# A change to a kernel

A Trainium2 kernel in Tile. Each change is traced through the code before it is run; then its result is given, and at the end why.

## The inputs

From the reference program:

~~~python
D_MODEL = 1024
BATCH = 1
SEQ = 256
DEPTH = 2
DEC_BATCH = 8
DEC_SEQ = 4
PAST_LEN = 1024
PAGE_SIZE = 128
HEAD_DIM = 64
MIX_WIDTH = D_MODEL
SGU_WIDTH = MIX_WIDTH // 4
SGU_GROUPS = 4
SGU_GROUP_DIM = SGU_WIDTH // SGU_GROUPS
ATT_WIDTH = MIX_WIDTH - SGU_WIDTH
N_ATT_HEADS = ATT_WIDTH // HEAD_DIM
DIL_PATTERNS = ((128, 1), (512, 4), (2048, 16))
HEADS_PER_PATTERN = N_ATT_HEADS // len(DIL_PATTERNS)
ROT_DIM = HEAD_DIM // 4
ROPE_THETA = 500000.0
CHUNK = 128
QBLOCK = 128
N_MEM = 256
MEM_HEADS = 4
MEM_HEAD_DIM = D_MODEL // MEM_HEADS
D_FF = 4 * D_MODEL
IN_COLS = 3 * ATT_WIDTH + 2 * SGU_WIDTH
DEEPNORM_ALPHA = (2 * DEPTH) ** 0.25
DEEPNORM_BETA = (8 * DEPTH) ** -0.25
LN_EPS = 1e-5
NEG = -1e30
kernel_name = 'hymba_style_dilated_attn_chunk_sgu_deepnorm_step'
_first_inputs = setup_inputs
_narrow_inputs = setup_inputs
~~~

The reference program's inputs, by name, type and shape:

~~~text
x_prompt: float32 [1, 256, 1024]
x_sample: float32 [8, 4, 1024]
cache_kv_w128: float32 [2, 8, 128, 2, 4, 64]
cache_kv_w512: float32 [2, 8, 512, 2, 4, 64]
cache_kv_w2048: float32 [2, 8, 1024, 2, 4, 64]
cache_mem_kv: float32 [2, 8, 256, 2, 4, 256]
mem_prompt: float32 [1, 256, 1024]
w_in: float32 [2, 1024, 2816]
sgu_ln_g: float32 [2, 256]
sgu_ln_b: float32 [2, 256]
w_spatial: float32 [2, 4, 128, 128]
b_spatial: float32 [2, 4, 128]
w_mix_out: float32 [2, 1024, 1024]
ln1_g: float32 [2, 1024]
ln1_b: float32 [2, 1024]
w_xq: float32 [2, 1024, 1024]
w_xkv: float32 [2, 1024, 2048]
w_xo: float32 [2, 1024, 1024]
ln2_g: float32 [2, 1024]
ln2_b: float32 [2, 1024]
w_up: float32 [2, 1024, 4096]
w_down: float32 [2, 4096, 1024]
ln3_g: float32 [2, 1024]
ln3_b: float32 [2, 1024]
~~~

## The kernel

This version passes the check below. Parts that the changes do not touch are left out, as marked.

~~~python
from contextlib import ExitStack
import numpy as np
import concourse.bass as bass
import concourse.tile as tile
from concourse import mybir
from concourse.bass_utils import run_bass_kernel_spmd
F32 = mybir.dt.float32
F32R = mybir.dt.float32r
AF = mybir.ActivationFunctionType
ALU = mybir.AluOpType
AX = mybir.AxisListType
D = 1024
SEQ = 256
NB = 8
NT = 4
NS = NB * NT
TOK = SEQ + NS
DEPTH = 2
PAST = 1024
KT = 8
ATT = 768
ALPHA = (2 * DEPTH) ** 0.25
EPS = 1e-5
NEG = -1e30
EXP_LN = "natural_log_exp_and_others"
FOLDED = 2
SPLIT_AHEAD = 300
GELU_C = float(np.sqrt(2.0 / np.pi))
C_ID, C_ONE, C_MQ, C_MD, C_BD, C_RC, C_RS, C_RP, C_END = 0, 128, 256, 1024, 1440, 1472, 1760, 2048, 2080
def constants():
    c = np.zeros((128, C_END), np.float32)
    c[:, C_ID:C_ID + 128] = np.eye(128)
    c[:, C_ONE:C_ONE + 128] = 1.0 / D
    dist = 128 + np.arange(128)[:, None] - np.arange(256)[None, :]
    for g, (win, dil) in enumerate(((128, 1), (512, 4), (2048, 16))):
        ok = (dist >= 0) & (dist <= win) & (dist % dil == 0)
        c[:, C_MQ + 256 * g:C_MQ + 256 * (g + 1)] = np.where(ok, 0.0, NEG)
    r = np.arange(128)
    t, b = r // 32, (r % 32) // 4
    c[:, C_MD:C_MD + 128] = np.where(np.arange(128)[None, :] >= t[:, None], 0.0, NEG)
    n = np.arange(32)
    nb, nt = n // 4, n % 4
    same = nb[None, :] == b[:, None]
# ... lines 44 to 47 left out
    pos = np.concatenate([np.arange(SEQ), PAST + np.tile(np.arange(NT), NB)]).astype(np.float32)
# ... lines 49 to 60 left out
    def __getattr__(self, name):
        return self
    def __call__(self, *a, **k):
        return self
    def __getitem__(self, i):
        return self
    def __enter__(self):
        return self
    def __exit__(self, *a):
        return False
class Stream:
    def __init__(self, pool, nc, tag, shape, bufs, order, source, recording):
        self.pool, self.nc, self.tag, self.shape, self.bufs = pool, nc, tag, shape, bufs
        self.order, self.source, self.recording = order, source, recording
        self.issued, self.pos, self.tiles = 0, 0, {}
    def issue(self, n=1):
        if self.recording:
            return
        while n and self.issued < min(len(self.order), max(self.pos - 1, 0) + self.bufs):
            t = self.pool.tile(self.shape, F32, name=self.tag, tag=self.tag, bufs=self.bufs)
            for dst, src in self.source(t, self.order[self.issued]):
                self.nc.sync.dma_start(out=dst, in_=src)
            self.tiles[self.issued] = t
            self.issued += 1
            n -= 1
    def request(self, key, ahead):
        i = self.pos
        self.pos += 1
        if self.recording:
            self.order.append(key)
            return self.pool.tile(self.shape, F32)
        assert self.order[i] == key
        self.issue(max(i + 1 - self.issued, ahead))
        return self.tiles.pop(i)
class Tasks:
    def __init__(self):
        self.now = 0.0
        self.flags = {}
        self.bg = []
    def flag(self, name, latency=1200.0):
        self.flags[name] = self.now + latency
    def add(self, gen, prio=5, wait=None, delay=0.0):
        self.bg.append([prio, wait if wait else self.now + delay, gen])
        self.bg.sort(key=lambda e: e[0])
    def ready(self, e):
        return self.flags.get(e[1], 1e18) if isinstance(e[1], str) else e[1]
# ... lines 107 to 126 left out
    def run(self, main, rate, until=None):
        credit = 0.0
        for cost in main:
            credit = min(credit + cost * rate, 4000.0)
            while credit > 0:
                r = self.step()
                if r is None:
                    break
                credit -= r
            if until is not None and until in self.flags:
                break
    def drain(self):
        while self.bg:
            self.step(True)
def build(ctx, tc, I, O, worder, corder, recording):
    nc = tc.nc
    V, S, G, T = nc.vector, nc.scalar, nc.gpsimd, nc.tensor
    sb = ctx.enter_context(tc.tile_pool(name="sb", bufs=1))
    pp = ctx.enter_context(tc.tile_pool(name="pp", bufs=1, space=bass.MemoryType.PSUM))
    def slot(shape, dt=F32, name="slot"):
        return sb.tile(shape, dt, name=name, tag="slot", bufs=8)
    def etile(name="e", w=TOK):
        return sb.tile([128, w], F32, name=name, tag="e", bufs=6)
    def ptile(w, name="p3"):
        return sb.tile([128, w], F32, name=name, tag="p3", bufs=3)
    def small(w, name="sm"):
        return sb.tile([128, w], F32, name=name, tag="small", bufs=12)
    def lnt(name):
        return sb.tile([128, TOK], F32, name=name, tag="ln" + name)
    def stg(name="stg"):
        return sb.tile([128, 512], F32, name=name, tag="stg", bufs=2)
    def acc(name="acc"):
        return pp.tile([128, 512], F32, name=name, tag="acc", bufs=3)
    def tr(name="tr"):
        return pp.tile([128, 512], F32, name=name, tag="tr", bufs=3)
    def dec(name="dec"):
        return pp.tile([128, 512], F32, name=name, tag="dec", bufs=2)
    def wsrc(t, key):
        name, l, k0, c0 = key
        return [(t, I[name][l, k0:k0 + 1024, c0:c0 + 256].rearrange("(k p) n -> p k n", p=128))]
    def csrc(t, key):
        name, l, i, kv = key
# ... lines 169 to 172 left out
        dst = t.rearrange("p (t c) -> p t c", t=4)
# ... lines 174 to 190 left out
    W = Weights()
    W.parts = {}
    def split_to(j):
        while W.done <= min(j, 2 * len(worder) - 1):
# ... lines 195 to 199 left out
            h = sb.tile([128, KT, 128], F32R, name="wh", tag="wh", bufs=3)
            lo = sb.tile([128, KT, 128], F32R, name="wl", tag="wl", bufs=3)
            with tc.high_priority(offset=SPLIT_AHEAD):
                S.activation(h, raw, AF.Copy)
                V.tensor_sub(lo, raw, h.bitcast(F32))
            W.parts[k] = (h, lo)
            W.done += 1
    def weights(key):
        i = W.pos
        W.pos += 1
        if recording:
            if i % 2 == 0:
                worder.append(key)
            return nc, nc
        split_to(i + 2)
        return W.parts.pop(i)
    def mm3(ps, wt, H, L, k, first, last):
        wh, wl = wt
        T.matmul(ps, wh[:, k], H[:, k], start=first, stop=False)
        T.matmul(ps, wh[:, k], L[:, k], start=False, stop=False)
        T.matmul(ps, wl[:, k], H[:, k], start=False, stop=last)
    def linear(name, l, k0, tiles, H, L, N, evac, norm=None, folded=0):
        for i, c in enumerate(tiles):
            if i == 1 and folded:
                for _ in norm.todo:
                    pass
            h, lo, cols = (norm.H, norm.L, TOK + 2) if i < folded else (H, L, N)
            for a in range(2):
                wt = weights((name, l, k0, 256 * c))
                p = acc()
                for k in range(KT):
                    mm3(p[:, :cols], wt, h, lo, k, k == 0, k == KT - 1)
                tasks.now += 24 * (cols * 0.4167 + 3)
                if i < folded:
                    evac(2 * c + a, *norm.fold(p))
                else:
                    evac(2 * c + a, p[:, :N], None)
                yield 24 * (cols * 0.4167 + 3)
    const = sb.tile([128, C_END], F32, name="const")
    nc.sync.dma_start(out=const[:, 0:C_MQ], in_=I["const"][:, 0:C_MQ])
    ident = const[:, C_ID:C_ID + 128]
    ones = const[:, C_ONE:C_ONE + 128]
    mq = const[:, C_MQ:C_MQ + 768].rearrange("p (g k) -> p g k", g=3)
# ... lines 243 to 254 left out
    lnr = sb.tile([96, 128], F32, name="lnr")
# ... lines 256 to 260 left out
    zq = sb.tile([128, 2304], F32, name="zq")
    zp = [sb.tile([128, 1184], F32, name=f"zp{i}") for i in range(2)]
    z2 = sb.tile([128, 640], F32, name="z2")
    zn = sb.tile([128, 2, 128], F32, name="zn")
# ... lines 265 to 269 left out
    def diag(z, base, outer, n_outer, inner, n_inner, last=1):
        v = z[:, base:base + outer * n_outer] if base + outer * n_outer <= z.shape[1] else None
        assert v is not None
        v = v.rearrange("p (i r) -> p i r", r=outer)[:, :, 0:inner * n_inner]
        return v.rearrange("p i (j s) -> p i j s", s=inner)[:, :, :, 0:last]
    if recording:
        diag = lambda *a: nc
    xres = sb.tile([128, KT, TOK], F32, name="xres")
# ... lines 278 to 280 left out
        ps = tr()
# ... lines 282 to 288 left out
    lnp = sb.tile([128, 96], F32, name="lnp")
    def norm_parameters():
        p0 = tr()
        T.transpose(p0[:, 0:96], lnr[0:96, :], ident[0:96, 0:96])
        S.copy(lnp, p0[:, 0:96])
        yield 110, 0
    def lncol(j, a, l, n):
        c = 32 * j + 16 * a + 8 * l + n
        return lnp[:, c:c + 1]
    def scaled_input():
        for n in range(KT):
            G.tensor_add(xres[:, n], xH[:, n].bitcast(F32), xL[:, n].bitcast(F32))
            G.tensor_scalar(xres[:, n], xres[:, n], ALPHA, None, op0=ALU.mult)
            yield 0, 2000
    tasks.add(scaled_input(), 6, delay=10000)
    tasks.add(norm_parameters(), 6, delay=30000)
    class LN:
        def __init__(self, j, l, fold=True):
            self.s, self.q, self.c = lnt("s"), lnt("q"), lnt("c")
            self.done, self.centered = [], False
            self.sums = []
            self.j, self.l = j, l
            self.H = None
            self.folds = fold
        def fold_input(self, n):
            if self.H is None:
                self.H = slot([128, KT, TOK + 2], F32R, name="fH")
                self.L = slot([128, KT, TOK + 2], F32R, name="fL")
                gb = lnp[:, 32 * self.j:32 * self.j + 32].rearrange("p (a l n) -> p n a l", a=2, l=2)[:, :, :, self.l]
                S.activation(self.H[:, :, TOK:], gb, AF.Copy)
                V.tensor_sub(self.L[:, :, TOK:], gb, self.H[:, :, TOK:].bitcast(F32))
            g = lncol(self.j, 0, self.l, n)
            S.activation(self.H[:, n, :TOK], xres[:, n], AF.Copy, scale=g)
            V.scalar_tensor_tensor(out=self.L[:, n, :TOK], in0=xres[:, n], scalar=g,
                                   in1=self.H[:, n, :TOK].bitcast(F32), op0=ALU.mult, op1=ALU.subtract)
        def fold(self, ps):
            w = small(2, "fw")
            V.tensor_copy(w, ps[:, TOK:TOK + 2])
            e = etile("fy")
            V.scalar_tensor_tensor(out=e, in0=self.s, scalar=w[:, 0:1], in1=ps[:, :TOK],
                                   op0=ALU.mult, op1=ALU.subtract)
            V.scalar_tensor_tensor(out=e, in0=e, scalar=-1.0, in1=self.q, op0=ALU.mult, op1=ALU.mult)
            return e, w[:, 1:2]
        def sums_of(self, n):
# ... lines 333 to 341 left out
            elif len(self.sums) > 2:
                eng = V if n == 7 else G
                eng.tensor_add(self.s, self.s, xres[:, n])
                eng.tensor_add(self.q, self.q, e)
        def add(self, n, ps, bias):
            V.tensor_add(xres[:, n], xres[:, n], ps)
            if self.centered:
                self.shift()
                self.sums_of(n)
            else:
                self.done.append(n)
            if n == 1:
                G.tensor_add(self.s, xres[:, 0], xres[:, 1])
                tasks.add(self.center(), 0, delay=1500)
        def center(self):
            pc = tr()
            T.matmul(pc[:, :TOK], ones, self.s, start=True, stop=True)
            S.activation(self.c, pc[:, :TOK], AF.Copy, scale=4.0)
            self.centered = True
            for k in self.done:
                V.tensor_sub(xres[:, k], xres[:, k], self.c)
                self.sums_of(k)
            self.next = self.done[-1] + 1
            self.shift()
            yield 500, 0
        def shift(self):
            if self.next < KT:
                k = self.next
                G.tensor_sub(xres[:, k], xres[:, k], self.c)
                self.next += 1
        def stats(self):
            pd, pq = tr(), tr()
            T.matmul(pd[:, :TOK], ones, self.s, start=True, stop=True)
            T.matmul(pq[:, :TOK], ones, self.q, start=True, stop=True)
            m2, rstd = self.c, self.q
            S.activation(self.s, pd[:, :TOK], AF.Copy)
            S.activation(m2, pd[:, :TOK], AF.Square)
            V.scalar_tensor_tensor(out=m2, in0=pq[:, :TOK], scalar=EPS, in1=m2, op0=ALU.add, op1=ALU.subtract)
            S.activation(m2, m2, AF.Ln)
            S.activation(rstd, m2, AF.Exp, scale=-0.5)
        def apply(self, H, L=None, last=False):
            j, l, y = self.j, self.l, {}
            for i in range(KT + 2):
                if i < KT:
                    y[i] = etile("y")
                    (V if i in (0, 1, 4) else G).tensor_sub(y[i], xres[:, i], self.s)
                n = i - 1
                if 0 <= n < KT:
                    V.scalar_tensor_tensor(out=y[n], in0=y[n], scalar=lncol(j, 0, l, n), in1=self.q,
                                           op0=ALU.mult, op1=ALU.mult)
                    if H is not None:
                        S.activation(H[:, n], y[n], AF.Identity, bias=lncol(j, 1, l, n))
                n = i - 2
                if n >= 0 and not last:
                    if L is not None:
                        V.scalar_tensor_tensor(out=L[:, n], in0=y[n], scalar=lncol(j, 1, l, n),
                                               in1=H[:, n].bitcast(F32), op0=ALU.add, op1=ALU.subtract)
                    G.tensor_scalar(xres[:, n], y[n], lncol(j, 1, l, n), ALPHA, op0=ALU.add, op1=ALU.mult)
                yield 0, 900
    def gelu2(dst, ps):
        e = etile("ge")
        S.activation(e, ps, AF.Square)
        V.tensor_scalar(e, e, 0.044715 * GELU_C, GELU_C, op0=ALU.mult, op1=ALU.add)
        V.tensor_mul(e, e, ps)
        S.activation(e, e, AF.Tanh)
        V.scalar_tensor_tensor(out=dst, in0=e, scalar=1.0, in1=ps, op0=ALU.add, op1=ALU.mult)
    SWAP = list(range(8, 16)) + list(range(8)) + list(range(16, 32))
    def rope(dst, ps):
        e, f = etile("ro"), etile("ro")
        V.stream_shuffle(out=f, in_=ps, mask=SWAP)
        V.tensor_mul(e, ps, rope_c)
        G.tensor_mul(f, f, rope_s)
        G.tensor_add(dst, e, f)
    P_OUT = ["kv_w128_prompt", "kv_w512_prompt", "kv_w2048_prompt"]
    S_OUT = ["kv_w128_sample", "kv_w512_sample", "kv_w2048_sample"]
    def layer(l, xH, xL, norm):
        tasks.flags.clear()
        flag = tasks.flag
        qT = slot([128, 6, TOK], name="qT")
        kT = slot([128, 6, TOK], name="kT")
        vn = slot([128, 2304], name="vn")
        misc = slot([128, 2304], name="misc")
        vs = vn[0:32, 1536:2304]
        u2 = misc[:, 0:576].rearrange("p (a t) -> p a t", a=2)
        gg = misc[:, 576:1152].rearrange("p (a t) -> p a t", a=2)
        gn = misc[:, 1152:1920].rearrange("p (a t) -> p a t", a=3)
        sgb = sb.tile([128, 2, 256], F32, name="sgb")
# ... lines 429 to 432 left out
        bsp = sb.tile([128, 2, 128], F32, name="bsp")
# ... lines 434 to 436 left out
        wst = sb.tile([128, 4, 128], F32, name="wst")
        wbd = sb.tile([32, 4, 32], F32, name="wbd")
        def spatial_weights():
            wm = wsn.rearrange("p (g s) -> p g s", g=4)
            G.affine_select(out=wm, in_=wm, pattern=[[0, 4], [-1, 128]], compare_op=ALU.is_ge,
                            fill=0.0, base=0, channel_multiplier=1)
            ps = tr()
            for g in range(4):
                T.transpose(ps[:, 128 * g:128 * g + 128], wsn[:, 128 * g:128 * g + 128], ident)
            S.copy(wst.rearrange("p g t -> p (g t)"), ps)
            yield 450, 2500
            ps = tr()
            T.matmul(ps[0:32, 0:128], const[:, C_RP:C_RP + 32],
                     wst[:, :, None, 0:4].to_broadcast([128, 4, 8, 4]), start=True, stop=True)
            V.tensor_mul(wbd, ps[0:32, 0:128].rearrange("p (g t) -> p g t", g=4),
                         bd[:, None, :].to_broadcast([32, 4, 32]))
            yield 300, 0
        def evac_in(n, ps, bias):
            if bias is not None:
                V.tensor_scalar(ps, ps, bias, None, op0=ALU.add)
            if n >= 20:
                gelu2(gg[:, n - 20], ps)
                flag(f"gate{n - 20}")
                if n == 21:
                    S.preload_act_table_set(EXP_LN)
            elif n >= 18:
                gelu2(u2[:, n - 18], ps)
            elif n < 6:
                rope(qT[:, n], ps)
                flag(f"q{n}", 3500)
            elif n < 12:
                rope(kT[:, n - 6], ps)
                flag(f"k{n - 6}", 3500)
            else:
                g, a = divmod(n - 12, 2)
                vt[g, a] = etile("vt")
                S.copy(vt[g, a], ps)
                flag(f"v{n - 12}")
        vt = {}
        def natural(g, kv):
            src = (lambda a: vt[g, a]) if kv else (lambda a: kT[:, 2 * g + a])
            ps = tr()
            for tt in range(2):
                for a in range(2):
# ... lines 481 to 495 left out
            for a in range(2):
                T.transpose(ps[0:32, 128 * a:128 * a + 128], src(a)[:, 256:288], ident)
            if kv:
                dst = vs[:, 256 * g:256 * g + 256]
            else:
                dst = sb.tile([32, 256], F32, name="ks", tag="ks", bufs=1)
            S.copy(dst, ps[0:32, 0:256])
            nc.scalar.dma_start(out=O[S_OUT[g]][l, :, :, kv].rearrange("b t h d -> (b t) (h d)"), in_=dst)
            if kv:
                flag(f"vn{g}")
            yield 220, 0
        att = {}
        def gate_norm():
            yield "gate1"
            ps = tr()
            for tt in range(2):
                for a in range(2):
                    T.transpose(ps[:, 256 * tt + 128 * a:256 * tt + 128 * a + 128],
                                gg[:, a, 128 * tt:128 * tt + 128], ident)
            S.activation(gn[:, 0:2], ps.rearrange("p (t c) -> p t c", t=2), AF.Copy, scale=0.5)
            ps = tr()
            for a in range(2):
                T.transpose(ps[0:32, 128 * a:128 * a + 128], gg[:, a, 256:288], ident)
            S.activation(gn[0:32, 2], ps[0:32, 0:256], AF.Copy, scale=0.5)
            yield 700, 2000
            mv = small(6, "mv")
            for i in range(3):
                p = 128 if i < 2 else 32
                st = small(6, "st")
                V.bn_stats(out=st[0:p], in_=gn[0:p, i])
                V.bn_aggr(out=mv[0:p, 2 * i:2 * i + 2], in_=st[0:p])
                rs = small(2, "rs")
                V.tensor_scalar(rs[0:p, 0:1], mv[0:p, 2 * i + 1:2 * i + 2], EPS, None, op0=ALU.add)
                S.activation(rs[0:p, 0:1], rs[0:p, 0:1], AF.Ln)
                S.activation(rs[0:p, 1:2], rs[0:p, 0:1], AF.Exp, scale=-0.5)
                V.tensor_scalar(gn[0:p, i], gn[0:p, i], mv[0:p, 2 * i:2 * i + 1], rs[0:p, 1:2],
                                op0=ALU.subtract, op1=ALU.mult)
                G.tensor_mul(gn[0:p, i], gn[0:p, i], sgb[0:p, 0])
                G.tensor_add(gn[0:p, i], gn[0:p, i], sgb[0:p, 1])
                yield 0, 500
            nc.scalar.dma_start(out=O["chunk_v_sample"][l].rearrange("b t c -> (b t) c"), in_=gn[0:32, 2])
            flag("gn", 3000)
        def sgu():
            H, L = att["H"], att["L"]
            for pr in range(2):
                ps = tr()
                for c in range(2):
                    for g2 in range(2):
                        g = 2 * pr + g2
                        T.matmul(ps[64 * g2:64 * g2 + 64, 128 * c:128 * c + 128],
                                 gn[:, c, 64 * g:64 * g + 64], wst[:, g, :],
                                 start=(c == 0), stop=True, skip_group_check=True)
                for g2 in range(2):
                    g = 2 * pr + g2
                    T.matmul(ps[64 * g2:64 * g2 + 64, 256:288], gn[0:32, 2, 64 * g:64 * g + 64],
                             wbd[:, g, :], start=False, stop=True, skip_group_check=True)
                e = etile("sg")
                for c in range(2):
                    V.tensor_add(e[:, 128 * c:128 * c + 128], ps[:, 128 * c:128 * c + 128], bsp[:, pr])
                V.tensor_add(e[:, 256:288].rearrange("p (b t) -> p b t", t=4),
                             ps[:, 256:288].rearrange("p (b t) -> p b t", t=4),
                             bsp[:, pr, None, 0:4].to_broadcast([128, 8, 4]))
                V.scalar_tensor_tensor(out=e, in0=e, scalar=0.5, in1=u2[:, pr], op0=ALU.mult, op1=ALU.mult)
                S.activation(H[:, 6 + pr], e, AF.Copy)
                V.tensor_sub(L[:, 6 + pr], e, H[:, 6 + pr].bitcast(F32))
                yield 900, 0
        def prompt_scores(p):
            pt = slot([128, 2, 3, 384], name="pt")
            att[f"pt{p}"] = pt
            for h2 in range(2):
                r = slice(64 * h2, 64 * h2 + 64)
                ba, bb, bc = tr(), tr(), tr()
                for g in range(3):
                    dst = ba[:, 256 * g:256 * g + 256] if g < 2 else bb[:, 0:256]
                    T.matmul(dst, qT[r, 2 * g + p, 128:256], kT[r, 2 * g + p, 0:256], start=True, stop=True)
                for g in range(3):
                    T.matmul(bc[:, 128 * g:128 * g + 128], qT[r, 2 * g + p, 0:128], kT[r, 2 * g + p, 0:128],
                             start=True, stop=True)
                s1, s0 = ptile(768), ptile(384)
                m = small(8, "m")
                V.tensor_tensor_reduce(out=s1[:, 0:512], in0=ba, in1=mq[:, 0:2].rearrange("p g k -> p (g k)"),
                                       scale=1.0, scalar=-3e38, op0=ALU.add, op1=ALU.max, accum_out=m[:, 0:1])
                V.tensor_tensor_reduce(out=s1[:, 512:768], in0=bb[:, 0:256], in1=mq[:, 2],
                                       scale=1.0, scalar=-3e38, op0=ALU.add, op1=ALU.max, accum_out=m[:, 1:2])
                V.tensor_tensor_reduce(out=s0.rearrange("p (g k) -> p g k", g=3),
                                       in0=bc[:, 0:384].rearrange("p (g k) -> p g k", g=3), in1=mq[:, :, 128:256],
                                       scale=1.0, scalar=-3e38, op0=ALU.add, op1=ALU.max, accum_out=m[:, 2:3])
                V.tensor_scalar(m[:, 0:1], m[:, 0:1], m[:, 1:2], -0.125, op0=ALU.max, op1=ALU.mult)
                V.tensor_scalar(m[:, 2:3], m[:, 2:3], -0.125, None, op0=ALU.mult)
                S.activation(s1, s1, AF.Exp, bias=m[:, 0:1], scale=0.125, accum_out=m[:, 4:5])
                S.activation(s0, s0, AF.Exp, bias=m[:, 2:3], scale=0.125, accum_out=m[:, 5:6])
                yield 2000, 4500
                V.reciprocal(m[:, 6:8], m[:, 4:6])
                V.tensor_scalar(s1, s1, m[:, 6:7], None, op0=ALU.mult)
                V.tensor_scalar(s0, s0, m[:, 7:8], None, op0=ALU.mult)
                yield 0, 1500
                for g in range(3):
                    ps = tr()
                    T.transpose(ps[:, 0:128], s0[:, 128 * g:128 * g + 128], ident)
                    for k in range(2):
                        T.transpose(ps[:, 128 + 128 * k:256 + 128 * k],
                                    s1[:, 256 * g + 128 * k:256 * g + 128 * k + 128], ident)
                    if g == 1:
                        V.tensor_copy(pt[:, h2, g], ps[:, 0:384])
                    else:
                        S.copy(pt[:, h2, g], ps[:, 0:384])
                yield 1000, 0
            flag(f"pt{p}")
        def prompt_pv(p):
            H, L, pt = att["H"], att["L"], att.pop(f"pt{p}")
            for g in range(3):
                ps = acc()
                for tt in range(2):
                    for h2 in range(2):
                        c = 256 * g + 64 * (2 * p + h2)
                        o = ps[64 * h2:64 * h2 + 64]
                        if tt == 0:
                            T.matmul(o[:, 0:256], vn[:, c:c + 64], pt[:, h2, g, 0:256],
                                     start=True, stop=False, skip_group_check=True)
                        else:
                            T.matmul(o[:, 128:256], vn[:, 768 + c:768 + c + 64], pt[:, h2, g, 256:384],
# ... lines 617 to 620 left out
        def unit_transpose(cu):
            kt = sb.tile([128, 8, 128], F32, name="kt", tag="kt", bufs=2)
            for i in range(2):
                ps = tr()
                for j in range(4):
                    c = 512 * i + 128 * j
                    T.transpose(ps[:, 128 * j:128 * j + 128], cu[:, c:c + 128], ident)
                if i:
                    V.tensor_copy(kt[:, 4:8].rearrange("p a k -> p (a k)"), ps)
                else:
                    S.copy(kt[:, 0:4].rearrange("p a k -> p (a k)"), ps)
            return kt
        def decode_scores():
# ... lines 634 to 658 left out
            for g in range(3):
# ... lines 660 to 669 left out
                for i in range((2, 8, 4)[g]):
                    kt = unit_transpose(cs.request((f"g{g}", l, i, 0), 1))
                    cost = 900
                    if pend:
                        score(*pend.pop())
                        cost = 1500
                    pend.append((g, i, kt))
                    yield cost, 0
                score(*pend.pop())
                for pr in range(2):
                    for h2 in range(2):
                        r = slice(64 * h2, 64 * h2 + 64)
                        q = qT[r, 2 * g + pr, 256:288]
                        G.tensor_copy(zn[r, pr].rearrange("p (t b h) -> p t b h", t=4, b=8)[:, :, :, 2 * pr + h2],
                                      q.rearrange("p (b t) -> p t b", t=4))
                yield 600, 3000
                for pr in range(2):
                    T.matmul(sc[:, 320 + 32 * g:352 + 32 * g], zn[:, pr], kT[:, 2 * g + pr, 256:288],
                             start=False, stop=(pr == 1), skip_group_check=True)
                yield 800, 0
            sm = ptile(416, "dp")
            m = small(4, "dm")
            V.tensor_tensor_reduce(out=sm, in0=sc[:, 0:416], in1=md, scale=1.0, scalar=-3e38,
                                   op0=ALU.add, op1=ALU.max, accum_out=m[:, 0:1])
            V.tensor_scalar(m[:, 0:1], m[:, 0:1], -0.125, None, op0=ALU.mult)
            S.activation(sm, sm, AF.Exp, bias=m[:, 0:1], scale=0.125, accum_out=m[:, 1:2])
            yield 0, 2500
            V.reciprocal(m[:, 2:3], m[:, 1:2])
            V.tensor_scalar(sm, sm, m[:, 2:3], None, op0=ALU.mult)
            s2 = sb.tile([128, 2, 64], F32, name="s2")
            G.tensor_copy(s2, sm[:, None, 256:320].to_broadcast([128, 2, 64]))
            yield 0, 1500
            ps = tr()
            for g in range(2):
                T.transpose(ps[:, 128 * g:128 * g + 128], sm[:, 128 * g:128 * g + 128], ident)
            T.transpose(ps[:, 256:384], s2.rearrange("p a k -> p (a k)"), ident)
            for g in range(2):
                src = ps[:, 128 * g:128 * g + 128].rearrange("p (q b j) -> p b q j", q=4, b=8)
# ... lines 708 to 713 left out
            pn = sb.tile([32, 3, 128], F32, name="pn")
# ... lines 715 to 720 left out
        def decode_pv():
# ... lines 722 to 724 left out
            for g in range(3):
                for i in range((2, 8, 4)[g]):
                    cu = cs.request((f"g{g}", l, i, 1), 1)
                    for t in range(4):
                        mv = cu[:, 256 * t:256 * t + 256]
                        if g == 0:
                            b = 4 * i + t
                            T.matmul(o01[:, 0:256], zp[0][:, 128 * b:128 * b + 128], mv, start=(b == 0),
                                     stop=False, skip_group_check=True)
                        else:
                            z, dst = (zp[1], o01[:, 256:512]) if g == 1 else (z2, o2[:, 0:256])
                            c = 128 * i + 32 * t
                            T.matmul(dst[32 * t:32 * t + 32], z[:, c:c + 32], mv, start=(g == 2 and i == 0),
                                     stop=False, skip_group_check=True)
                    yield 1700 if g == 0 else 520, 300 if g == 0 else 1500
            for g in range(3):
                yield f"vn{g}"
                dst = o01[:, 256 * g:256 * g + 256] if g < 2 else o2[:, 0:256]
                T.matmul(dst, pn[:, g], vs[:, 256 * g:256 * g + 256], start=False, stop=True,
                         skip_group_check=True)
            od = ptile(768, "od")
            S.copy(od[:, 0:512], o01)
            V.tensor_copy(od[:, 512:768], o2[:, 0:256])
            yield 1300, 1500
            at = sb.tile([128, 6, 32], F32, name="at")
            for gs in ((0, 1), (2,)):
                ps = tr()
                n = 2 * len(gs)
                for i in range(n):
                    c = 256 * gs[0] + 128 * i
                    T.transpose(ps[:, 128 * i:128 * i + 128], od[:, c:c + 128], ident)
                for pr in range(2):
                    for h2 in range(2):
                        r = slice(64 * h2, 64 * h2 + 64)
                        src = ps[r, 0:128 * n].rearrange("p (g a t b h) -> p g a b t h", g=n // 2, a=2, t=4, b=8)
                        dst = at[r].rearrange("p (g a) (b t) -> p g a b t", a=2, t=4)
                        for k, g in enumerate(gs):
                            V.tensor_copy(dst[:, g, pr], src[:, k, pr, :, :, 2 * pr + h2])
                yield 450, 0
            yield "att"
            H, L = att["H"], att["L"]
            S.activation(H[:, 0:6, 256:288], at, AF.Copy)
            V.tensor_sub(L[:, 0:6, 256:288], at, H[:, 0:6, 256:288].bitcast(F32))
        def prompt_all():
            for p in range(2):
                for g in range(3):
                    yield f"k{2 * g + p}"
                    yield f"q{2 * g + p}"
                yield from prompt_scores(p)
# ... lines 774 to 776 left out
            tasks.add(natural(g, 1), 2, f"v{2 * g + 1}")
            tasks.add(natural(g, 0), 5, f"k{2 * g + 1}")
        tasks.add(prompt_all(), 3)
        tasks.add(gate_norm(), 4)
        tasks.add(spatial_weights(), 6, delay=25000)
        tasks.run(linear("w_in", l, 0, [3, 0, 4, 1, 5, 2, 9, 10, 6, 7, 8], xH, xL, TOK, evac_in,
                         norm, 0 if norm is None else FOLDED), 1.5)
        att["H"] = slot([128, KT, TOK], F32R, name="attH")
        att["L"] = slot([128, KT, TOK], F32R, name="attL")
        flag("att", 0)
        tasks.add(sgu(), 6, "gn")
        tasks.add(prompt_pv(0), 3, "pt0")
        tasks.add(prompt_pv(1), 3, "pt1")
        tasks.drain()
        mem_nat = slot([128, 2, D], name="mem_nat")
        nc.sync.dma_start(out=mem_nat, in_=I["mem_prompt"][0].rearrange("(a p) d -> p a d", p=128))
        memH = slot([128, KT, 256], F32R, name="memH")
        memL = slot([128, KT, 256], F32R, name="memL")
        def mem_in():
            for n2 in range(4):
                ps = tr()
                for j in range(4):
                    n, a = 2 * n2 + j // 2, j % 2
                    T.transpose(ps[:, 128 * j:128 * j + 128], mem_nat[:, a, 128 * n:128 * n + 128], ident)
                p3 = ps.rearrange("p (n t) -> p n t", n=2)
                S.activation(memH[:, 2 * n2:2 * n2 + 2], p3, AF.Copy)
                V.tensor_sub(memL[:, 2 * n2:2 * n2 + 2], p3, memH[:, 2 * n2:2 * n2 + 2].bitcast(F32))
                yield 450, 0
        tasks.add(mem_in(), delay=12000)
# ... lines 806 to 808 left out
        qx = slot([128, KT, TOK], name="qx")
        def evac_q(n, ps, bias):
            S.activation(qx[:, n], ps, AF.Identity, bias=bias)
            flag(f"qx{n}")
# ... lines 813 to 817 left out
        def mem_natural(h, kv, src):
            ps = tr()
            for t in range(2):
                for a in range(2):
                    T.transpose(ps[:, 256 * t + 128 * a:256 * t + 128 * a + 128],
                                src[a][:, 128 * t:128 * t + 128], ident)
            p3 = ps.rearrange("p (t c) -> p t c", t=2)
            if kv:
                S.copy(vm[:, :, 256 * h:256 * h + 256], p3)
                if h == 3:
                    nc.scalar.dma_start(out=mt_out[:, :, 1].rearrange("p t h d -> p t (h d)"), in_=vm)
            else:
                s = stg().rearrange("p (t c) -> p t c", t=2)
                S.copy(s, p3)
                nc.scalar.dma_start(out=mt_out[:, :, 0, h], in_=s)
            if kv:
                flag(f"vm{h}")
            yield 450, 0
        vtm = {}
        def evac_kv(n, ps, bias):
            if n < 8:
                S.copy(kTm[:, n], ps)
                if n % 2:
                    flag(f"km{n // 2}")
            else:
                vtm[n] = etile("vtm", 256)
                S.copy(vtm[n], ps)
                if n % 2:
                    tasks.add(mem_natural((n - 8) // 2, 1, [vtm.pop(n - 1), vtm.pop(n)]), 3, delay=1200)
        ox = {"H": slot([128, KT, TOK], F32R, name="oxH"), "L": slot([128, KT, TOK], F32R, name="oxL")}
        def cross_prompt(h):
            yield f"km{h}"
            sa = tr()
            for qt in range(2):
                for kd in range(2):
                    T.matmul(sa[:, 256 * qt:256 * qt + 256], qx[:, 2 * h + kd, 128 * qt:128 * qt + 128],
                             kTm[:, 2 * h + kd], start=(kd == 0), stop=(kd == 1))
            p = ptile(512, "cp")
            m = small(6, "cm")
            V.reduce_max(m[:, 0:2], sa.rearrange("p (q k) -> p q k", q=2), axis=AX.X)
            V.tensor_scalar(m[:, 0:2], m[:, 0:2], -0.0625, None, op0=ALU.mult)
            for qt in range(2):
                S.activation(p[:, 256 * qt:256 * qt + 256], sa[:, 256 * qt:256 * qt + 256], AF.Exp,
                             bias=m[:, qt:qt + 1], scale=0.0625, accum_out=m[:, 2 + qt:3 + qt])
            yield 1700, 3000
            V.reciprocal(m[:, 4:6], m[:, 2:4])
            for qt in range(2):
                V.tensor_scalar(p[:, 256 * qt:256 * qt + 256], p[:, 256 * qt:256 * qt + 256],
                                m[:, 4 + qt:5 + qt], None, op0=ALU.mult)
            yield 0, 1500
            yield f"vm{h}"
            ps = tr()
            for mt in range(2):
                for qt in range(2):
                    T.transpose(ps[:, 256 * mt + 128 * qt:256 * mt + 128 * qt + 128],
                                p[:, 256 * qt + 128 * mt:256 * qt + 128 * mt + 128], ident)
            pt = stg("cpt")
            V.tensor_copy(pt, ps)
            yield 450, 1200
            for kd in range(2):
                o = acc()
                for mt in range(2):
                    c = 256 * h + 128 * kd
                    T.matmul(o[:, 0:256], vm[:, mt, c:c + 128], pt[:, 256 * mt:256 * mt + 256],
                             start=(mt == 0), stop=(mt == 1))
                n = 2 * h + kd
                S.activation(ox["H"][:, n, 0:256], o[:, 0:256], AF.Copy)
                V.tensor_sub(ox["L"][:, n, 0:256], o[:, 0:256], ox["H"][:, n, 0:256].bitcast(F32))
                yield 850, 0
        def cross_decode():
# ... lines 888 to 893 left out
            def score(b, mt, kt):
                for kd in range(2):
                    for h in range(4):
                        c = 128 * b + 32 * h
                        T.matmul(sc[32 * h:32 * h + 32, 128 * mt:128 * mt + 128], zp[kd][:, c:c + 32],
                                 kt[:, 2 * h + kd], start=(b == 0 and mt == 0 and kd == 0),
                                 stop=(b == 7 and kd == 1), skip_group_check=True)
# ... lines 901 to 942 left out
            H = ox["H"].rearrange("p (h k) t -> p h k t", k=2)[:, :, :, 256:288]
            L = ox["L"].rearrange("p (h k) t -> p h k t", k=2)[:, :, :, 256:288]
# ... lines 945 to 947 left out
        def lane(h0):
            yield from cross_prompt(h0)
            yield from cross_prompt(h0 + 2)
# ... lines 951 to 964 left out
        def up(j):
            H = slot([128, KT, TOK], F32R, name="hH")
            L = slot([128, KT, TOK], F32R, name="hL")
            hid[j] = (H, L)
            def evac(n, ps, bias):
                n -= 8 * j
                r = etile("r")
                if bias is None:
                    S.activation(r, ps, AF.Relu)
                else:
                    S.activation(r, ps, AF.Relu, bias=bias)
                S.activation(H[:, n], r, AF.Square)
                V.tensor_mul(r, r, r)
                V.tensor_sub(L[:, n], r, H[:, n].bitcast(F32))
            tasks.run(linear("w_up", l, 0, range(4 * j, 4 * j + 4), xH, xL, TOK, evac, norm=ln,
                             folded=0 if j else FOLDED), 0.6)
        def down(j):
            H, L = hid.pop(j)
            if j < 3:
                def evac(n, ps, bias):
                    V.tensor_add(xres[:, n], xres[:, n], ps)
            else:
                evac = ln.add
            tasks.run(linear("w_down", l, 1024 * j, range(4), H, L, TOK, evac), 0.3)
        up(0)
        up(1)
# ... lines 991 to 1004 left out
        tasks.add(ln.apply(y, last=True), 0)
# ... lines 1006 to 1020 left out
    norm = None
    for l in range(DEPTH):
        xH, xL, norm = layer(l, xH, xL, norm)
_INS = ["x_prompt", "x_sample", "cache_kv_w128", "cache_kv_w512", "cache_kv_w2048", "cache_mem_kv", "mem_prompt",
        "w_in", "sgu_ln_g", "sgu_ln_b", "w_spatial", "b_spatial", "w_mix_out", "ln1_g", "ln1_b",
        "w_xq", "w_xkv", "w_xo", "ln2_g", "ln2_b", "w_up", "w_down", "ln3_g", "ln3_b"]
_OUTS = [("y_prompt", (1, SEQ, D)), ("y_sample", (NB, NT, D)),
# ... lines 1028 to 1031 left out
def kernel(**inputs):
# ... lines 1033 to 1036 left out
    I = {n: nc.dram_tensor(n, a.shape, mybir.dt.from_np(a.dtype), kind="ExternalInput").ap()
         for n, a in arrays.items()}
    O = {n: nc.dram_tensor("out_" + n, s, F32, kind="ExternalOutput").ap() for n, s in _OUTS}
# ... lines 1040 to 1048 left out
~~~

## The check

Each version is built for the chip and then run in the instruction-level simulator with its race detector on. The run must end, and the outputs must be finite and agree with the reference within bounds. A version can fail by a data race, a semaphore race, a deadlock, NaN or inf, wrong values, a read of memory that it has not written, or a refusal by the build. The simulator fills memory that was never written with NaN and refuses most reads of bytes that still belong to an earlier tile. Tile gives a tile its slot at its first write; tiles of one tag take their slots in the order in which the code first writes them, while other ready work may be reordered; a deadlock over slots is found when the kernel is built.

## Change 1, to the kernel above

~~~diff
--- before.py
+++ after.py
@@ -23,7 +23,7 @@
 EPS = 1e-5
 NEG = -1e30
 EXP_LN = "natural_log_exp_and_others"
-FOLDED = 2
+FOLD_UP, FOLD_IN, APPLY_UP, APPLY_IN = 2, 4, 1, 3
 SPLIT_AHEAD = 300
 GELU_C = float(np.sqrt(2.0 / np.pi))
 C_ID, C_ONE, C_MQ, C_MD, C_BD, C_RC, C_RS, C_RP, C_END = 0, 128, 256, 1024, 1440, 1472, 1760, 2048, 2080
@@ -148,7 +148,7 @@
     def etile(name="e", w=TOK):
         return sb.tile([128, w], F32, name=name, tag="e", bufs=6)
     def ptile(w, name="p3"):
-        return sb.tile([128, w], F32, name=name, tag="p3", bufs=3)
+        return sb.tile([128, w], F32, name=name, tag="p3", bufs=2)
     def small(w, name="sm"):
         return sb.tile([128, w], F32, name=name, tag="small", bufs=12)
     def lnt(name):
@@ -218,9 +218,9 @@
         T.matmul(ps, wh[:, k], H[:, k], start=first, stop=False)
         T.matmul(ps, wh[:, k], L[:, k], start=False, stop=False)
         T.matmul(ps, wl[:, k], H[:, k], start=False, stop=last)
-    def linear(name, l, k0, tiles, H, L, N, evac, norm=None, folded=0):
+    def linear(name, l, k0, tiles, H, L, N, evac, norm=None, folded=0, apply_at=1):
         for i, c in enumerate(tiles):
-            if i == 1 and folded:
+            if i == apply_at and folded:
                 for _ in norm.todo:
                     pass
             h, lo, cols = (norm.H, norm.L, TOK + 2) if i < folded else (H, L, N)
@@ -398,13 +398,15 @@
                                                in1=H[:, n].bitcast(F32), op0=ALU.add, op1=ALU.subtract)
                     G.tensor_scalar(xres[:, n], y[n], lncol(j, 1, l, n), ALPHA, op0=ALU.add, op1=ALU.mult)
                 yield 0, 900
-    def gelu2(dst, ps):
+    def gelu(dst, ps):
         e = etile("ge")
-        S.activation(e, ps, AF.Square)
-        V.tensor_scalar(e, e, 0.044715 * GELU_C, GELU_C, op0=ALU.mult, op1=ALU.add)
-        V.tensor_mul(e, e, ps)
-        S.activation(e, e, AF.Tanh)
-        V.scalar_tensor_tensor(out=dst, in0=e, scalar=1.0, in1=ps, op0=ALU.add, op1=ALU.mult)
+        S.activation(e, ps, AF.Square, scale=float(np.sqrt(0.044715 * GELU_C)))
+        V.scalar_tensor_tensor(out=e, in0=e, scalar=GELU_C, in1=ps, op0=ALU.add, op1=ALU.mult)
+        V.tensor_scalar(e, e, -44.0, None, op0=ALU.max)
+        S.activation(e, e, AF.Exp, scale=-2.0)
+        V.tensor_scalar(e, e, 1.0, None, op0=ALU.add)
+        V.reciprocal(e, e)
+        V.tensor_mul(dst, e, ps)
     SWAP = list(range(8, 16)) + list(range(8)) + list(range(16, 32))
     def rope(dst, ps):
         e, f = etile("ro"), etile("ro")
@@ -455,12 +457,10 @@
             if bias is not None:
                 V.tensor_scalar(ps, ps, bias, None, op0=ALU.add)
             if n >= 20:
-                gelu2(gg[:, n - 20], ps)
+                gelu(gg[:, n - 20], ps)
                 flag(f"gate{n - 20}")
-                if n == 21:
-                    S.preload_act_table_set(EXP_LN)
             elif n >= 18:
-                gelu2(u2[:, n - 18], ps)
+                gelu(u2[:, n - 18], ps)
             elif n < 6:
                 rope(qT[:, n], ps)
                 flag(f"q{n}", 3500)
@@ -512,11 +512,11 @@
                 for a in range(2):
                     T.transpose(ps[:, 256 * tt + 128 * a:256 * tt + 128 * a + 128],
                                 gg[:, a, 128 * tt:128 * tt + 128], ident)
-            S.activation(gn[:, 0:2], ps.rearrange("p (t c) -> p t c", t=2), AF.Copy, scale=0.5)
+            S.copy(gn[:, 0:2], ps.rearrange("p (t c) -> p t c", t=2))
             ps = tr()
             for a in range(2):
                 T.transpose(ps[0:32, 128 * a:128 * a + 128], gg[:, a, 256:288], ident)
-            S.activation(gn[0:32, 2], ps[0:32, 0:256], AF.Copy, scale=0.5)
+            S.copy(gn[0:32, 2], ps[0:32, 0:256])
             yield 700, 2000
             mv = small(6, "mv")
             for i in range(3):
@@ -555,46 +555,52 @@
                 V.tensor_add(e[:, 256:288].rearrange("p (b t) -> p b t", t=4),
                              ps[:, 256:288].rearrange("p (b t) -> p b t", t=4),
                              bsp[:, pr, None, 0:4].to_broadcast([128, 8, 4]))
-                V.scalar_tensor_tensor(out=e, in0=e, scalar=0.5, in1=u2[:, pr], op0=ALU.mult, op1=ALU.mult)
+                V.tensor_mul(e, e, u2[:, pr])
                 S.activation(H[:, 6 + pr], e, AF.Copy)
                 V.tensor_sub(L[:, 6 + pr], e, H[:, 6 + pr].bitcast(F32))
                 yield 900, 0
         def prompt_scores(p):
             pt = slot([128, 2, 3, 384], name="pt")
             att[f"pt{p}"] = pt
+            sc, ms = [], []
             for h2 in range(2):
-                r = slice(64 * h2, 64 * h2 + 64)
-                ba, bb, bc = tr(), tr(), tr()
-                for g in range(3):
-                    dst = ba[:, 256 * g:256 * g + 256] if g < 2 else bb[:, 0:256]
-                    T.matmul(dst, qT[r, 2 * g + p, 128:256], kT[r, 2 * g + p, 0:256], start=True, stop=True)
-                for g in range(3):
-                    T.matmul(bc[:, 128 * g:128 * g + 128], qT[r, 2 * g + p, 0:128], kT[r, 2 * g + p, 0:128],
+                sc.append(ptile(1152).rearrange("p (g k) -> p g k", g=3))
+                ms.append(small(12, "m"))
+            for g in range(3):
+                b = [tr(), tr()]
+                for h2 in range(2):
+                    r = slice(64 * h2, 64 * h2 + 64)
+                    T.matmul(b[h2][:, 0:256], qT[r, 2 * g + p, 128:256], kT[r, 2 * g + p, 0:256],
                              start=True, stop=True)
-                s1, s0 = ptile(768), ptile(384)
-                m = small(8, "m")
-                V.tensor_tensor_reduce(out=s1[:, 0:512], in0=ba, in1=mq[:, 0:2].rearrange("p g k -> p (g k)"),
-                                       scale=1.0, scalar=-3e38, op0=ALU.add, op1=ALU.max, accum_out=m[:, 0:1])
-                V.tensor_tensor_reduce(out=s1[:, 512:768], in0=bb[:, 0:256], in1=mq[:, 2],
-                                       scale=1.0, scalar=-3e38, op0=ALU.add, op1=ALU.max, accum_out=m[:, 1:2])
-                V.tensor_tensor_reduce(out=s0.rearrange("p (g k) -> p g k", g=3),
-                                       in0=bc[:, 0:384].rearrange("p (g k) -> p g k", g=3), in1=mq[:, :, 128:256],
-                                       scale=1.0, scalar=-3e38, op0=ALU.add, op1=ALU.max, accum_out=m[:, 2:3])
-                V.tensor_scalar(m[:, 0:1], m[:, 0:1], m[:, 1:2], -0.125, op0=ALU.max, op1=ALU.mult)
-                V.tensor_scalar(m[:, 2:3], m[:, 2:3], -0.125, None, op0=ALU.mult)
-                S.activation(s1, s1, AF.Exp, bias=m[:, 0:1], scale=0.125, accum_out=m[:, 4:5])
-                S.activation(s0, s0, AF.Exp, bias=m[:, 2:3], scale=0.125, accum_out=m[:, 5:6])
-                yield 2000, 4500
-                V.reciprocal(m[:, 6:8], m[:, 4:6])
-                V.tensor_scalar(s1, s1, m[:, 6:7], None, op0=ALU.mult)
-                V.tensor_scalar(s0, s0, m[:, 7:8], None, op0=ALU.mult)
+                for h2 in range(2):
+                    r = slice(64 * h2, 64 * h2 + 64)
+                    T.matmul(b[h2][:, 256:384], qT[r, 2 * g + p, 0:128], kT[r, 2 * g + p, 0:128],
+                             start=True, stop=True)
+                for h2 in range(2):
+                    for i, (k0, k1, c) in enumerate(((0, 256, 0), (256, 384, 128))):
+                        V.tensor_tensor_reduce(out=sc[h2][:, g, k0:k1], in0=b[h2][:, k0:k1], in1=mq[:, g, c:256],
+                                               scale=1.0, scalar=-3e38, op0=ALU.add, op1=ALU.max,
+                                               accum_out=ms[h2][:, 3 * i + g:3 * i + g + 1])
+                yield 700, 1500
+            for h2 in range(2):
+                s, m = sc[h2], ms[h2]
+                V.reduce_max(m[:, 6:8], m[:, 0:6].rearrange("p (i g) -> p i g", i=2), axis=AX.X)
+                V.tensor_scalar(m[:, 6:8], m[:, 6:8], -0.125, None, op0=ALU.mult)
+                for i, (k0, k1) in enumerate(((0, 256), (256, 384))):
+                    S.activation(s[:, :, k0:k1], s[:, :, k0:k1], AF.Exp, bias=m[:, 6 + i:7 + i], scale=0.125,
+                                 accum_out=m[:, 8 + i:9 + i])
+            yield 0, 4500
+            for h2 in range(2):
+                s, m = sc[h2], ms[h2]
+                V.reciprocal(m[:, 10:12], m[:, 8:10])
+                for i, (k0, k1) in enumerate(((0, 256), (256, 384))):
+                    V.tensor_scalar(s[:, :, k0:k1], s[:, :, k0:k1], m[:, 10 + i:11 + i], None, op0=ALU.mult)
                 yield 0, 1500
                 for g in range(3):
                     ps = tr()
-                    T.transpose(ps[:, 0:128], s0[:, 128 * g:128 * g + 128], ident)
+                    T.transpose(ps[:, 0:128], s[:, g, 256:384], ident)
                     for k in range(2):
-                        T.transpose(ps[:, 128 + 128 * k:256 + 128 * k],
-                                    s1[:, 256 * g + 128 * k:256 * g + 128 * k + 128], ident)
+                        T.transpose(ps[:, 128 + 128 * k:256 + 128 * k], s[:, g, 128 * k:128 * k + 128], ident)
                     if g == 1:
                         V.tensor_copy(pt[:, h2, g], ps[:, 0:384])
                     else:
@@ -780,7 +786,7 @@
         tasks.add(gate_norm(), 4)
         tasks.add(spatial_weights(), 6, delay=25000)
         tasks.run(linear("w_in", l, 0, [3, 0, 4, 1, 5, 2, 9, 10, 6, 7, 8], xH, xL, TOK, evac_in,
-                         norm, 0 if norm is None else FOLDED), 1.5)
+                         norm, 0 if norm is None else FOLD_IN, APPLY_IN), 1.5)
         att["H"] = slot([128, KT, TOK], F32R, name="attH")
         att["L"] = slot([128, KT, TOK], F32R, name="attL")
         flag("att", 0)
@@ -845,6 +851,7 @@
                 if n % 2:
                     tasks.add(mem_natural((n - 8) // 2, 1, [vtm.pop(n - 1), vtm.pop(n)]), 3, delay=1200)
         ox = {"H": slot([128, KT, TOK], F32R, name="oxH"), "L": slot([128, KT, TOK], F32R, name="oxL")}
+        cw = slot([128, 4, 512], name="cw")
         def cross_prompt(h):
             yield f"km{h}"
             sa = tr()
@@ -852,7 +859,7 @@
                 for kd in range(2):
                     T.matmul(sa[:, 256 * qt:256 * qt + 256], qx[:, 2 * h + kd, 128 * qt:128 * qt + 128],
                              kTm[:, 2 * h + kd], start=(kd == 0), stop=(kd == 1))
-            p = ptile(512, "cp")
+            p = cw[:, h]
             m = small(6, "cm")
             V.reduce_max(m[:, 0:2], sa.rearrange("p (q k) -> p q k", q=2), axis=AX.X)
             V.tensor_scalar(m[:, 0:2], m[:, 0:2], -0.0625, None, op0=ALU.mult)
@@ -977,7 +984,7 @@
                 V.tensor_mul(r, r, r)
                 V.tensor_sub(L[:, n], r, H[:, n].bitcast(F32))
             tasks.run(linear("w_up", l, 0, range(4 * j, 4 * j + 4), xH, xL, TOK, evac, norm=ln,
-                             folded=0 if j else FOLDED), 0.6)
+                             folded=0 if j else FOLD_UP, apply_at=APPLY_UP), 0.6)
         def down(j):
             H, L = hid.pop(j)
             if j < 3:
~~~

### Trace

1. The hunks, in order.
 - `FOLDED = 2` becomes four constants: `FOLD_UP` 2, `FOLD_IN` 4, `APPLY_UP` 1, `APPLY_IN` 3.
 - Tag "p3" goes from 3 slots to 2.
 - `linear` takes `apply_at`.
 - `gelu2` (tanh, doubled result) becomes `gelu` (exp, true result); `evac_in` calls it and loses a table preload.
 - `gate_norm` and `sgu` drop their factors 0.5.
 - `prompt_scores` is rewritten: two `ptile(1152)`, two `small(12)`, and two "tr" banks per pattern g.
 - `w_in` uses the new fold constants.
 - `cross_prompt` keeps its probabilities in `cw`, a "slot" tile, instead of a "p3" tile.
 - `w_up` names the new constants with its old values.

2. Folding in `w_in`, layer 1. Trips i=0,1,2 use `norm.H`; at i=3 `if i == apply_at and folded` drains `norm.todo`; i=3 still takes `norm.H`; i=4 takes `H`, which the apply has written. Does the apply spoil what fold reads at i=3? `apply` only reads `self.s` and `self.q`; it rewrites `xres`, which `fold` does not read. At layer 0 `folded` is 0, so the drain is skipped. Tiles 3, 0, 4, 1 give n = 6,7,0,1,8,9,2,3, all rope outputs, and `evac_in` adds the bias before rope. The fold closes as correct.

3. "slot" tiles in that stretch: fH, fL, kT (i=0), qT (i=1), xH, xL (i=3) make six. misc comes at i=6. `pt` of p=0 needs q4, hence i=5, after the last matmul on fH at i=3. Later the set is xH, xL, qT, kT, pt0, misc, pt1, vn: eight of eight. attH and attL follow once xH and xL end with `w_in`. The count holds.

4. "e" tiles, six: fold holds one and rope two more; the apply holds about three and is emitted between evacuations. Its tiles are released by instructions already emitted in that loop, so nothing later is awaited.

5. `gelu`. Square with scale sqrt(0.044715·C) gives 0.044715·C·x²; adding C and multiplying by x gives u. The clamp at -44 makes exp(-2u) at most e^88, about 1.65e38, finite in fp32. After +1 and the reciprocal, the product with x is x·sigmoid(2u) = 0.5x(1+tanh u). Both 0.5 factors are dropped in `gate_norm` and `sgu`, so the values agree. Each Vector instruction has at most one PSUM tensor, as the Trainium skill's PSUM page asks. The removed preload guarded no data.

6. Arithmetic of `prompt_scores`. `sc[h2]` is [128,3,384]: columns 0:256 for the second query block, 256:384 for the first. Maxima go to column 3*i+g: 0..2 for i=0, 3..5 for i=1. `reduce_max` over g fills 6:8, exp sums fill 8:10, reciprocals fill 10:12; twelve columns are allocated. Masks `mq[:, g, 0:256]` and `mq[:, g, 128:256]` match the old ones. Transposes put the first-block part in 0:128 and the other in 128:384, the old `pt` layout.

7. PSUM: are two start=True matmuls in one bank harmful? The second clears written bits over the bank but not data, per the Trainium skill's PSUM page, and neither group accumulates further. The heads sit on different row tiles (partitions 0:64 and 64:128) but write `b[0]` and `b[1]`, two separate tiles, so no row-tile collision arises.

8. Space. p3 was 3·768·4 = 9216 bytes and is 2·1152·4 = 9216. "small" grows from 8 to 12 columns over 12 buffers, a few hundred bytes at most. `cw` is 8192 bytes, below the 9280 of fH.

9. `cw` raises the cross stage to qx, memH, memL, oxH, oxL, cw, and kTm and vm if those are slot tiles (left out): at most eight among these. `cross_decode` is partly left out. Each head writes its own `cw[:, h]` by exp before reading it.

10. The p3 tag with 2 slots. Which printed users may be live at once? `sc.append(ptile(1152)...)` runs twice and both tiles live until the last transposes. `sm = ptile(416, "dp")` in `decode_scores` is live from its reduce to its transposes. These are separate background generators whose emission `step` interleaves. Before the change prompt held two (s1, s0) and decode one: three of three, so no emission order made either wait on a later-coded release. Now three tiles are wanted from two slots.

11. Can the wait close into a cycle? Suppose `sc[0]` and `sc[1]` have been written at g=0 and `sm` comes next in code. The first write of `sm` waits for an `sc` release, which needs the prompt transposes into `ps = tr()`. Decode's own `ps = tr()` reads `sm`. If decode's tr is coded before prompt's tr, the "tr" first-write order holds the prompt transposes behind a decode transpose that needs `sm`. That is sm → sc release → prompt tr → decode tr → sm, a cycle that reordering ready work cannot break.

12. Do the delays allow that order? After the dp reduce, decode yields 2500 and then 1500 before its tr: about 4000. Prompt needs 1500·3 after its chunks, 4500 after exp and 1500 before its first tr: about 10500 of delay from the first write of `sc`. So a dp emitted in roughly the first 6500 of a `prompt_scores` closes the cycle. Emission in other positions need not: after prompt's last transposes have been coded, the wait is on earlier code only.

13. When is dp emitted? `prompt_scores(0)` needs q4 and k4. The last decode pattern, g=2, needs `qT[r, 2 * g + pr, ...]` for pr=0,1, hence q4 and q5, one column step (2952) after q4. It then transposes four units at 900 to 1500, yields 600 with delay 3000, then 800, then reaches dp. With main work interleaved this is some 10000 to 17000 after prompt 0 begins, while prompt 0 and prompt 1 together span more than 20000. The dp write therefore falls plausibly inside prompt 1's early part. The decode task's priority, the hidden part of `decode_scores` and `step` are left out, so the exact position cannot be fixed.

14. Mirror case: dp first, then `sc[0]` in the second slot and `sc[1]` waiting. The `b[1]` banks of g=0,1,2 stay unread and fill all three tr slots. If all three chunks (3000 of delay) are coded before decode's tr (4000), this locks too.

15. `od` is written late in `decode_pv`, after `sm`, and its own reads follow without a competing need; it adds at most a further wait.

16. Weighing: values, fold, slots and PSUM close. What stays open is the p3 tag, with three live tiles over two slots and a tr order that can complete a cycle in a wide window. The forecast is a slot deadlock found at build, moderately likely because the task order is not printed. Should it pass, the riskiest access is the first write of `sm`, closed only if it is coded outside both `prompt_scores` windows.

Verdict before the run: it deadlocks (chance of passing: 45 in 100).

### Result

The version deadlocked.

~~~text
DeadlockException: Deadlock detected!
Tile sgb_6306 (needed by I-6307, InstDMACopy from kernel.py::431) is waiting for a slot of tag 'sgb' (without tag= or offset=, a tile's tag is its name) of pool 'sb' (bufs=1); all of that tag's slots are held by sgb_148.
Tile bsp_6311 (needed by I-6312, InstDMACopy from kernel.py::437) is waiting for a slot of tag 'bsp' (without tag= or offset=, a tile's tag is its name) of pool 'sb' (bufs=1); all of that tag's slots are held by bsp_153.
Tile cu_1487 (needed by I-1488, InstDMACopy from kernel.py::82) is waiting for a slot of tag 'cu' (without tag= or offset=, a tile's tag is its name) of pool 'sb' (bufs=5); all of that tag's slots are held by cu_1080, cu_1095, cu_1126, cu_1157, cu_1474.
Tile dp_1300 (needed by I-1302, InstCustomDveAnt from kernel.py::698) is waiting for a slot of tag 'p3' of pool 'sb' (bufs=2); all of that tag's slots are held by p3_958, p3_960.
Tile wraw_1934 (needed by I-1935, InstDMACopy from kernel.py::82) is waiting for a slot of tag 'wraw' (without tag= or offset=, a tile's tag is its name) of pool 'sb' (bufs=3); all of that tag's slots are held by wraw_1369, wraw_1498, wraw_1871.
Tile wh_1903 (needed by I-1905, InstActivation from kernel.py::203) is waiting for a slot of tag 'wh' (without tag= or offset=, a tile's tag is its name) of pool 'sb' (bufs=3); all of that tag's slots are held by wh_1500, wh_1556, wh_1873.
If the tiles on a line above must be live at the same time, raise bufs= for their tag or give some of them another tag.
  line 1051, in kernel: with tile.TileContext(nc, schedule_with_timeline_sim=True) as tc, ExitStack() as ctx:
~~~

## Trying a fix

Steps 10 and 11 found it: `dp_1300` waits because `p3_958` and `p3_960`, the two `sc` tiles, fill p3. The other lines likely follow. `od` repeats the slip; `stg` supplies both without new space, `od` being copied and transposed in halves.

~~~diff
--- before.py
+++ after.py
@@ -694,5 +694,5 @@
                              start=False, stop=(pr == 1), skip_group_check=True)
                 yield 800, 0
-            sm = ptile(416, "dp")
+            sm = stg("dp")[:, 0:416]
             m = small(4, "dm")
             V.tensor_tensor_reduce(out=sm, in0=sc[:, 0:416], in1=md, scale=1.0, scalar=-3e38,
@@ -749,14 +749,16 @@
                 T.matmul(dst, pn[:, g], vs[:, 256 * g:256 * g + 256], start=False, stop=True,
                          skip_group_check=True)
-            od = ptile(768, "od")
-            S.copy(od[:, 0:512], o01)
-            V.tensor_copy(od[:, 512:768], o2[:, 0:256])
             yield 1300, 1500
             at = sb.tile([128, 6, 32], F32, name="at")
             for gs in ((0, 1), (2,)):
+                od = stg("od")
+                if gs[0] == 0:
+                    S.copy(od, o01)
+                else:
+                    V.tensor_copy(od[:, 0:256], o2[:, 0:256])
                 ps = tr()
                 n = 2 * len(gs)
                 for i in range(n):
-                    c = 256 * gs[0] + 128 * i
+                    c = 128 * i
                     T.transpose(ps[:, 128 * i:128 * i + 128], od[:, c:c + 128], ident)
                 for pr in range(2):
~~~

With `dp` and `od` gone, p3 no longer couples prompt and decode. Only `dp` holds a `stg` slot across yields; each `od` half is released before the next yield, leaving the second slot to `natural`, which likely needs one at a time. No bytes are added. The left-out `natural` lines and the cross stage's slot count, with `cw`, remain open risks that the first deadlock may have hidden. Chance of passing: 68 in 100.

The patched version passed the check.

The pass confirms that the build no longer deadlocks and the outputs agree; the patched version was not run on a chip. It cures the fault; that `od` repeats the slip was never tested alone. It takes a `stg` slot while `dp` lives, and it copies `o01` one yield later and `o2` two yields later than before. Another place is a separate `dp` tag, space allowing. "Only `dp`" is false: `stg("cpt")` also crosses a yield. "Halves" are 512 and 256 columns. That `natural` takes `stg` tiles one at a time rests on left-out lines. That p3 no longer couples prompt and decode is seen only in the printed lines, since parts of `decode_scores` and `decode_pv` are left out.

## Why change 1 failed

The deciding rule is the check's own: tiles of one tag are first written in the order in which the code writes them. A `ps = tr()` coded earlier can therefore hold back one coded later, even in another generator. Before the change, one head's `s1` and `s0` together with `dp` fitted the three slots of p3, so that order closed no cycle.

On a chip. The build stops while the instructions are being ordered, so no program exists and nothing reaches a chip.

The trace in hindsight. Steps 10 and 11 decided it. The result bears out the case of step 11 as to who held the slots and who waited; the part played by `tr` is argued from the code and not printed. The mirror of step 14, with `sc[1]` waiting, is not what this run met.

Step 10 is false where it keeps both `sc` tiles live until the last transposes: `sc[0]` is last read by its own head's transposes, which come before those of `sc[1]`. The case of step 11 stands, because there neither head's transposes could run.

Step 15 is false where it says that `od`'s reads follow "without a competing need". They are `T.transpose` into `ps = tr()`, the same need as `dp`'s. Whether `od` could have locked was not run; the patched version removes it from p3.

Steps 12 and 13 rested on the left-out `step` and part of `decode_scores`. The placement inside prompt 1 was a guess that the message does not confirm.

To carry over. When a change lengthens the life of tiles of one tag or cuts its `bufs`, list every interleaved generator that takes the tag. Then ask whether the wait for a slot can close into a cycle, for example through the first-write order or the slots of a second shared tag, here the order of `tr`.
